# A change to a kernel

A Trainium2 kernel in raw Bass. Each change is traced through the code before it is run; then its result is given, and at the end why.

## The inputs

From the reference program:

~~~python
D_MODEL = 1024
BATCH = 1
SEQ = 1024
DEPTH = 1
DEC_BATCH = 8
DEC_SEQ = 8
PAST_LEN = 4096
PAGE_SIZE = 128
FOX_HEADS = 8
FOX_HEAD_DIM = 64
FOX_WIDTH = FOX_HEADS * FOX_HEAD_DIM
FOX_SCALE = FOX_HEAD_DIM ** -0.5
Q_BLOCK = 128
GLA_HEADS = 4
GLA_DK = D_MODEL // 2 // GLA_HEADS
GLA_DV = D_MODEL // GLA_HEADS
GLA_KW = GLA_HEADS * GLA_DK
GLA_VW = GLA_HEADS * GLA_DV
GLA_RANK = 16
GLA_TAU = 16.0
GLA_CHUNK = 64
EPS = 1e-6
SPLIT_SIZES = (FOX_WIDTH, FOX_WIDTH, FOX_WIDTH, FOX_HEADS, FOX_WIDTH,
               GLA_KW, GLA_KW, GLA_VW, GLA_RANK, GLA_VW,
               D_MODEL, D_MODEL)
SPLIT_POINTS = tuple(int(v) for v in np.cumsum(SPLIT_SIZES)[:-1])
D_IN = int(sum(SPLIT_SIZES))
kernel_name = "fox_gla_parallel_gated_decoder_step"
_drawn_inputs = setup_inputs
def setup_inputs(seed: int = 0) -> dict:
    key = jax.random.key(seed)
    ks = jax.random.split(key, 20)
    n_pages = PAST_LEN // PAGE_SIZE
    n_used = DEC_BATCH * n_pages
    n_phys = n_used + n_used // 4
    f32 = jnp.float32
    nrm = jax.random.normal
    x_prompt = nrm(ks[0], (BATCH, SEQ, D_MODEL), f32)
    x_sample = nrm(ks[1], (DEC_BATCH, DEC_SEQ, D_MODEL), f32)
    cache_k = nrm(ks[2], (DEPTH, n_phys, PAGE_SIZE, FOX_HEADS, FOX_HEAD_DIM), f32)
    cache_v = nrm(ks[3], (DEPTH, n_phys, PAGE_SIZE, FOX_HEADS, FOX_HEAD_DIM), f32)
    cache_logf = jax.nn.log_sigmoid(5.0 + 1.5 * nrm(ks[4], (DEPTH, n_phys, PAGE_SIZE, FOX_HEADS), f32))
    state_gla = 0.5 * nrm(ks[5], (DEPTH, DEC_BATCH, GLA_HEADS, GLA_DK, GLA_DV), f32)
    page_table = jax.random.permutation(ks[6], n_phys)[:n_used].reshape(DEC_BATCH, n_pages).astype(jnp.int32)
    ln_g = 1.0 + 0.05 * nrm(ks[7], (DEPTH, D_MODEL), f32)
    w_in = nrm(ks[8], (DEPTH, D_MODEL, D_IN), f32) * D_MODEL ** -0.5
    fox_b_f = 3.0 + 3.0 * jax.random.uniform(ks[9], (DEPTH, FOX_HEADS), f32)
    q_norm_g = 1.0 + 0.05 * nrm(ks[10], (DEPTH, FOX_HEAD_DIM), f32)
    k_norm_g = 1.0 + 0.05 * nrm(ks[11], (DEPTH, FOX_HEAD_DIM), f32)
    gla_w_a2 = nrm(ks[12], (DEPTH, GLA_RANK, GLA_KW), f32) * GLA_RANK ** -0.5
    gla_b_a = 0.1 * nrm(ks[13], (DEPTH, GLA_KW), f32)
    gla_norm_g = 1.0 + 0.05 * nrm(ks[14], (DEPTH, GLA_DV), f32)
    w_up_a = nrm(ks[15], (DEPTH, FOX_WIDTH, D_MODEL), f32) * FOX_WIDTH ** -0.5
    w_up_b = nrm(ks[16], (DEPTH, GLA_VW, D_MODEL), f32) * GLA_VW ** -0.5
    w_out = nrm(ks[17], (DEPTH, D_MODEL, D_MODEL), f32) * D_MODEL ** -0.5
    return {"x_prompt": x_prompt, "x_sample": x_sample, "cache_k": cache_k, "cache_v": cache_v,
            "cache_logf": cache_logf, "state_gla": state_gla, "page_table": page_table,
            "ln_g": ln_g, "w_in": w_in, "fox_b_f": fox_b_f, "q_norm_g": q_norm_g, "k_norm_g": k_norm_g,
            "gla_w_a2": gla_w_a2, "gla_b_a": gla_b_a, "gla_norm_g": gla_norm_g,
            "w_up_a": w_up_a, "w_up_b": w_up_b, "w_out": w_out}
def setup_inputs(seed=0):
    import zlib
    import numpy as np
    out = dict(_drawn_inputs(seed))
    spreads = {}
    factors = {'cache_logf': 6.767, 'q_norm_g': 8.0, 'gla_norm_g': 3.796}
    for name, (base, spread) in spreads.items():
        noise = np.random.default_rng([zlib.crc32(name.encode()), seed]).standard_normal(out[name].shape)
        drawn = base * np.exp(spread * noise) if base else spread * noise
        out[name] = __import__('jax').numpy.asarray(drawn.astype(out[name].dtype))
    for name, factor in factors.items():
        out[name] = (out[name] * factor).astype(out[name].dtype)
    return out
~~~

## The kernel

This version passes the check below. Parts that the changes do not touch are left out, as marked.

~~~python
from contextlib import ExitStack
import numpy as np
import concourse.bass as bass
from concourse import mybir
F32 = mybir.dt.float32
F32R = mybir.dt.float32r
I32 = mybir.dt.int32
ALU = mybir.AluOpType
ACT = mybir.ActivationFunctionType
AX_X = mybir.AxisListType.X
ds = bass.ds
P = 128
D = 1024
SEQ = 1024
NB, TS = 8, 8
# ... lines 16 to 21 left out
NHP = H // 2
GH, DK, DV = 4, 128, 256
# ... lines 24 to 33 left out
CHUNKS = [(0, 384), (384, 384), (768, 320)]
LASTP = SEQ - CHUNKS[2][0]
TT = SEQ // P
# ... lines 37 to 43 left out
VEC_W = {}
# ... lines 45 to 49 left out
def constants():
# ... lines 51 to 61 left out
    quarter, pair, step = r // 32, r % 32 // TS, r % TS
    ok = (pair < 2) & (s[:, None] // TS == 2 * quarter + pair) & (s[:, None] % TS <= step)
    put("smpmax", np.where(ok, BIG, 0))
    put("smpmin", np.where(ok, -BIG, 0))
    scan = (np.arange(CHUNKS[0][1]) % CH != 0).astype(np.float32)
# ... lines 67 to 78 left out
def sigmoid_act(act, wait, inc, z, g, split=False):
    inc(act.activation(g, z, ACT.Abs), "g_abs")
    wait("g_abs")
    inc(act.activation(g, g, ACT.Exp, scale=-1.0), "g_exp")
    wait("g_exp")
    inc(act.activation(g, g, ACT.Ln, bias=1.0), "g_ln")
    if not split:
        sigmoid_act_end(act, wait, inc, g)
def sigmoid_act_end(act, wait, inc, g):
    wait("g_y")
    inc(act.activation(g, g, ACT.Exp), "g_sig")
def sigmoid_dve(dve, wait, inc, z, g):
    wait("g_ln")
    inc(dve.scalar_tensor_tensor(out=g, in0=z, scalar=0.0, in1=g, op0=ALU.min, op1=ALU.subtract), "g_y")
def fox_gla_step(nc, ins, outs, scratch):
    top = ExitStack()
    with top:
# ... lines 96 to 99 left out
        psum = top.enter_context(nc.psum_tensor("psum", [P, 8 * 512], F32))
        bank = [psum[:, n * 512:(n + 1) * 512] for n in range(8)]
# ... lines 102 to 106 left out
        def vv(name, rows=P, col=0, n=1):
            o, _ = VEC_W[name]
# ... lines 109 to 122 left out
        gates = nc.dram_tensor("tmp_gates", (2 * KT_, P, NT), F32, kind="Internal").ap()
# ... lines 124 to 126 left out
        for kind, x in tile_order() + late:
            sources.append(ins["w_tiles"][w_of["m"] + x if kind == "m" else 4 * NHP + 6 * x + kind])
        sources += [ins["w_up_b"][j] for j in range(KT_)]
        sources += [ins["w_tiles"][4 * NHP + 6 * GH + 2 * KT_ + j] for j in range(KT_)]
        stream = WeightStream(sem, ins["w_tiles"], sources, w_raw, w_hi, w_lo, h_hi, h_lo, bank)
# ... lines 132 to 140 left out
class WeightStream:
    def __init__(self, sem, dram, sources, raw, hi, lo, h_hi, h_lo, bank):
        self.dram, self.sources, self.raw, self.hi, self.lo = dram, sources, raw, hi, lo
        self.h_hi, self.h_lo, self.bank = h_hi, h_lo, bank
# ... lines 145 to 147 left out
        self.hi_set, self.lo_set = sem("w_hi_set"), sem("w_lo_set")
        self.projected = sem("w_projected")
        self.z_read = sem("z_read")
# ... lines 151 to 171 left out
    def load(self, sp, i, n):
        if self.per == 0:
            at = self.base + n + 2
            if at < len(self.sources):
                sp.wait_ge(self.lo_set, upto(0, 0, n + 2, self.base))
                sp.dma_start(self.raw[:], self.sources[at]).then_inc(self.loaded, 16)
# ... lines 178 to 193 left out
    def bank_of(self, n, c):
        return self.bank[self.ring[(3 * n + c) % len(self.ring)]][:, 0:CHUNKS[c][1]]
    def project(self, pe, i, n, c, ks=range(KT_)):
        t0, w = CHUNKS[c]
# ... lines 198 to 201 left out
        out = self.bank_of(n, c)
        for k in ks:
            for a, (wt, h) in enumerate(((self.hi, self.h_hi), (self.hi, self.h_lo), (self.lo, self.h_hi))):
# ... lines 205 to 208 left out
def build_inputs(nc, ins, outs, scratch, sem, sb, bank, con, vec, cc, vv, epsb, gq8, h_hi, h_lo, glr, stream):
    with ExitStack() as ctx:
# ... lines 211 to 228 left out
        x_scaled, x_turned, x_gained, h_hi_set, h_lo_set = (sem(n) for n in
            ("x_scaled", "x_turned", "x_gained", "h_hi_set", "h_lo_set"))
# ... lines 231 to 237 left out
        def tile_of(i, s):
            last = isinstance(i, int) and i == TT // 2
            return i * 2 + s, i, s, NSAMP if last else P, i * (2 * P) + s * P
        def tiles(eng):
# ... lines 242 to 249 left out
        with nc.Block() as block:
            @block.sync
            def _(sp):
# ... lines 253 to 259 left out
                for t, i, s, n, t0 in tiles(sp):
# ... lines 261 to 273 left out
            def _(pool):
# ... lines 275 to 279 left out
            def _(act):
# ... lines 281 to 294 left out
                for t, i, s, n, t0 in tiles(act):
# ... lines 296 to 309 left out
            def _(dve):
# ... lines 311 to 319 left out
                for t, i, s, n, t0 in tiles(dve):
# ... lines 321 to 337 left out
                for c, (t0, n) in enumerate(CHUNKS):
# ... lines 339 to 356 left out
            def _(pe):
# ... lines 358 to 360 left out
                for t, i, s, n, t0 in tiles(pe):
# ... lines 362 to 370 left out
                for c, (t0, n) in enumerate(CHUNKS):
                    for k in range(KT_):
                        for a, (w, h) in enumerate(((w_gate_hi, h_hi), (w_gate_hi, h_lo), (w_gate_lo, h_hi))):
# ... lines 374 to 381 left out
def build_fox(nc, ins, outs, scratch, sem, sb, psum, bank, cc, vv, epsb, gq8, stream, os_fm, q_s, k_s, newb):
# ... lines 383 to 387 left out
    with ExitStack() as ctx:
# ... lines 389 to 408 left out
        names = ("v_turned v_tok_set k_turned k_tok_set squared norm_mm norm_ln norm_inv "
                 "ks_kept g_abs g_exp g_ln g_y g_sig g_used s_mm s_masked s_read exp_set p_turned0 p_turned1 pt0 pt1 pv_mm "
                 "rden_set bc_mm o_scaled o_gated lf_turned2 lf_copied").split()
        S = {n: sem(n) for n in names}
# ... lines 413 to 420 left out
        def W(eng, name, i, per, k):
            eng.wait_ge(S[name], upto(i, per, k))
        def count(m, name):
            m.then_inc(S[name], 1)
        with nc.Block() as block:
            @block.sync
            def _(sp):
# ... lines 428 to 455 left out
            def _(pool):
# ... lines 457 to 467 left out
            def _(act):
# ... lines 469 to 493 left out
                with act.Fori(0, NHP) as i:
                    for n in range(4):
# ... lines 496 to 498 left out
                        for c, (t0, w) in enumerate(CHUNKS):
                            z = stream.bank_of(n, c)
# ... lines 501 to 514 left out
                            if n == G and c == 0:
                                act.wait_ge(stream.projected, stream.chunk(i, n, c))
                                W(act, "g_used", i, 2, 0)
                                sigmoid_act(act, lambda name: W(act, name, i, 3, 1), count, z, eg[:, 0:w])
# ... lines 519 to 524 left out
                    for t in range(TT):
                        if t in (2, 4):
                            c = t // 2
                            sigmoid_act_end(act, lambda name: W(act, name, i, 3, c + 1), count, eg[:, 0:CHUNKS[c][1]])
# ... lines 529 to 535 left out
                        if t in (1, 3):
# ... lines 537 to 539 left out
                            sigmoid_act(act, lambda name: W(act, name, i, 3, c + 1), count, inv[:, c - 1, 0:CHUNKS[c][1]],
                                        eg[:, 0:CHUNKS[c][1]], split=True)
# ... lines 542 to 546 left out
            def _(dve):
# ... lines 548 to 577 left out
                with dve.Fori(0, NHP) as i:
                    for n in range(4):
                        stream.split_lo(dve, i, n)
                        for c, (t0, w) in enumerate(CHUNKS):
                            z = stream.bank_of(n, c)
# ... lines 583 to 603 left out
                            if n == G and c == 0:
                                sigmoid_dve(dve, lambda name: W(dve, name, i, 3, 1), count, z, eg[:, 0:w])
# ... lines 606 to 614 left out
                    for t in range(TT + 1):
# ... lines 616 to 625 left out
                        if t in (1, 3):
                            c = t // 2 + 1
                            w = CHUNKS[c][1]
                            sigmoid_dve(dve, lambda name: W(dve, name, i, 3, c + 1), count, inv[:, c - 1, 0:w], eg[:, 0:w])
                        if t in (2, 4):
                            c = t // 2
                            t0, w = CHUNKS[c]
# ... lines 633 to 655 left out
            def _(pe):
# ... lines 657 to 711 left out
                def norm_sum(i, e):
                    w = CHUNKS[e % 3][1]
# ... lines 714 to 756 left out
SP = HALF // 512
V0, V1, GQ, GK, G0, G1 = range(6)
STAGES = NB + 2
LEAD = 12.0
LIFTED = ("kt", "pt", "pn", "od")
def decode_steps():
    out = []
    for s in range(STAGES):
        a, b = s - 1, s - 2
        has_k, has_a, has_b = s < NB, 0 <= a < NB, 0 <= b < NB
        for m in range(NPG // 4):
            if has_k:
                out += [(("kt", s, 4 * m + j), 0.45) for j in range(4)]
            if m == 0:
                if has_b:
                    out.append((("pt", b, NPG // 4 - 1), 0.25))
                if has_a:
                    out += [(("sc", a, NPG // 4 - 1), 1.0), (("new", a), 0.2), (("soft", a), 0), (("exp", a), 0), (("vn_load", a), 0)]
# ... lines 775 to 781 left out
            if m % 2 == 0 and s:
                out.append((("prep", s * SP + m // 2), 0))
# ... lines 784 to 787 left out
            if has_b:
                out += [((name, b), cost) for at, name, cost in ((1, "out", 0), (2, "od", 0.1)) if at == m]
            if has_a:
                out += [((name, a), cost) for at, name, cost in ((3, "sum", 0), (4, "pn", 0.1), (5, "pnv", 0.2)) if at == m]
    return out
GATES_AT_END = 4
def tile_order():
    out, m = [], 2 * KT_ - GATES_AT_END
    gates = [("m", x) for x in range(m)]
    for i in range(GH):
        mine = gates[m * i // GH:m * (i + 1) // GH]
        out += [(n, i) for n in (V0, V1, GQ, GK, G0)] + mine[:1]
        out += mine[1:] + [(G1, i)] if i < GH - 1 else [(G1, i)] + mine[1:]
    return out
def gla_steps():
    tiles = tile_order()
    at = {tile: n for n, tile in enumerate(tiles)}
    def z(tile):
        return [[(("z", at[tile], c, part), 1.0) for part in range(PARTS)] for c in range(3)]
    def mix(slow, quick):
        out, n = [], len(quick)
        for k, step in enumerate(slow):
            out += [step] + quick[k * n // len(slow):(k + 1) * n // len(slow)]
        return out
    def run_of(run, before):
# ... lines 813 to 825 stand in the diff
        extra |= {(V1, 0, p + 1): [(("vturn", i, 0, p), 0.44)] for p in range(3)}
        extra |= {(GQ, 0, p + 1): [(("vturn", i, 1, p), 0.44)] for p in range(2)}
        extra |= {(G0, 0, p + 1): [(("kturn", i, p), 0.44)] for p in range(3)}
        head, after_k = run_of([(n, i) for n in (V0, V1, GQ, GK)], last)
        body, last = run_of([tile for tile in tiles[at[G0, i]:at[V0, i + 1] if i + 1 < GH else len(tiles)]], after_k)
        cut = next(k for k, (step, _) in enumerate(body) if step == ("z", at[G0, i], 1, 0))
        out.append((("start", i), 0))
        for step in head + body[:cut]:
            out.append(step)
            if step[0][0] == "z":
                n, c, part = step[0][1:]
                out += extra.get((tiles[n][0], c, part), [])
                if states and (n, c) == (at[V0, i], 0):
                    out.append(states.pop(0))
        body = body[cut:]
        cut = next(k for k, (step, _) in enumerate(body) if step[0] == "z" and step[1] == at[G0, i] + 2)
        out += mix([x for t in range(3) for x in chain[t]], body[:cut])
        body = body[cut:]
# ... lines 844 to 854 stand in the diff
    steps, done, placed = [("prep", j) for j in range(SP)] + [("qbd", 0)], LEAD, 0.0
    while placed + gla[0][1] <= done:
        placed += gla[0][1]
        steps.append(gla.pop(0)[0])
    for step, cost in decode:
        steps.append(step)
        done += cost * (work - LEAD) / total
        while gla and placed + gla[0][1] <= done + 0.3:
            placed += gla[0][1]
            steps.append(gla.pop(0)[0])
# ... lines 865 to 871 stand in the diff
    GTS = TT + 1
    NK, NV, SLOTS = 5, 4, 5
    with ExitStack() as ctx:
        wa = sb(ctx, "wa", [P, DK])
        ba = sb(ctx, "ba", [P, 1])
        t1 = sb(ctx, "t1", [P, 384])
        tm = sb(ctx, "tm", [P, 384])
        kdec = sb(ctx, "kdec", [P, NT])
        q_in = sb(ctx, "q_in", [P, NT])
        k_in = sb(ctx, "k_in", [P, NT])
        v_fm = k_in
        b_last = sb(ctx, "b_last", [P, SEQ // CH + NB])
        e_last = sb(ctx, "e_last", [P, SEQ // CH + NB])
        v_tok = sb(ctx, "gv_tok", [P, GTS, DV])
        k_tok = sb(ctx, "gk_tok", [P, GTS, DK])
        gate = sb(ctx, "gate", [P, 2, NT])
        state = sb(ctx, "state", [P, 3, DV])
        att = sb(ctx, "att", [P, P])
        o_n = sb(ctx, "o_n", [P, DV])
        ost = sb(ctx, "ost", [P, 3])
        s0 = sb(ctx, "s0", [P, NB, DV])
# ... lines 893 to 905 left out
        parts = sb(ctx, "parts", [P, SP + 1])
# ... lines 907 to 913 left out
        for names, n in (("dc_mm dc_abs dc_exp dc_ln dc_min dc_y dc_cum", 3), ("v_turned vt_set", 6), ("kd_turned kd_set", 3),
                         ("bl_set", 2), ("eb_set en_set el_set dd_set ed_set ba_set wa_set st_zero", 1), ("kin_set", 3),
                         ("g_abs g_exp g_ln g_y g_sig", 6), ("m_abs m_exp m_ln m_y m_sig", 3), ("g_mul", 6), ("att_mm att_min att_set o_mm", GTS), ("u_mm", TT),
                         ("st_set", 2 * TT), ("ss_set sl_set sr_set on_set ot_mm gated", GTS), ("qd_set", 1), ("kr_set", 1),
# ... lines 918 to 920 left out
            for n_ in names.split():
                per[n_] = n
        S = {n: sem("c_" + n) for n in per}
# ... lines 924 to 932 left out
        steps = schedule()
        tiles = tile_order()
        at = {tile: n for n, tile in enumerate(tiles)}
        m_count = {tile: k for k, tile in enumerate(tile for tile in tiles if tile[0] == "m")}
        def W(eng, name, i, k):
            eng.wait_ge(S[name], upto(i, per[name], k))
        def inc(m, name):
            m.then_inc(S[name], 1)
        def run(eng, handlers):
            for st in steps:
                if st[0] in handlers:
                    handlers[st[0]](*st[1:])
        lift_of, copies = {}, {"act": 0, "dve": 0}
        for st in steps:
# ... lines 947 to 970 left out
        def lift_k(eng, copy, sig, s, p):
            wait_lifted(eng, "kt", s, p)
            W(eng, "sc_mm", 0, s * K_SETS + p // 4 - 1)
            copy(k_t[:, p // 4 % 2, :, p % 4 * PAGE:(p % 4 + 1) * PAGE], quarters(lift_bank("kt", s, p))).then_inc(sig, 1)
        def lift_p(eng, copy, sig, s, g):
            wait_lifted(eng, "pt", s, g)
            W(eng, "pv", 0, s * V_SETS + g - 1)
            copy(p_t[:, g % 2, 0:2 * P], lift_bank("pt", s, g)[:, 0:2 * P]).then_inc(sig, 1)
        rows = [slice(0, HD), slice(HD, P)]
        with nc.Block() as block:
            @block.sync
            def _(sp):
                sp.dma_start(pages[:], ins["page_table"]).then_inc(pg_in, 16)
                sp.wait_ge(pg_in, 16)
                def load(cache, s, p, dst, sig):
                    src = sp.value_load(pages[0:1, s * NPG + p:s * NPG + p + 1], min_val=0, max_val=NPHYS - 1)
                    sp.dma_start(dst, ins[cache][ds(src, 1)].rearrange("o p c -> (o p) c")).then_inc(sig, 16)
# ... lines 988 to 1003 left out
                def z(n, c, part):
                    if c == 1 and part == 1:
# ... lines 1006 to 1010 left out
                run(sp, {"kt": kstep, "pv": vstep, "z": z})
# ... lines 1012 to 1016 left out
            def _(pool):
# ... lines 1018 to 1020 left out
                def prep(j):
# ... lines 1022 to 1024 left out
                        wait_lifted(pool, "pt", (j - SLOTS) // SP, (j - SLOTS) % SP * 2 + 1)
                    s, c = j // SP, j % SP
                    for half in range(2):
                        for h in range(H):
                            r0 = head_row(h, half)
                            src = scratch["bias"][s * H + h:s * H + h + 1, half * HALF + c * 512:half * HALF + (c + 1) * 512]
                            pool.dma_start(sc[r0:r0 + TS, j % SLOTS, :], src.to_broadcast([TS, 512])).then_inc(sc_in[j % SLOTS], 16)
                def vn_load(s):
                    W(pool, "pvn", s, 0)
                    pool.dma_start(vn_raw, outs["v_s"].rearrange("a b t h d -> (a b) t (h d)")[s]).then_inc(vn_in, 16)
                def state_in(i, r):
                    if i:
                        pool.wait_ge(s1_out[r], i * 32)
                    for j in range(2):
                        pool.dma_start(s0[:, r + NHB * j, :], ins["state"][r + NHB * j, i]).then_inc(s0_in[r], 16)
                def att_step(i, t):
                    if t >= TT - NHB:
                        state_in(i, t - (TT - NHB))
                def satt(i):
                    W(pool, "st_set", i, 2 * TT)
                    pool.dma_start(outs["gla_p"][0, 0, i], state[:, 2 * TT % 3, :]).then_inc(st_out, 16)
                def sstate(i, r):
# ... lines 1047 to 1053 stand in the diff
                        W(pool, "m_sig", m_count[tiles[n]], c + 1)
                        pool.dma_start(gates[x, :, t0:t0 + w], tm[:, 0:w]).then_inc(m_out, 16)
                def end(i):
# ... lines 1057 to 1063 stand in the diff
                for r in range(NHB):
                    pool.wait_ge(s1_out[r], GH * 32)
            @block.scalar
            def _(act):
                opened(act, lift_act, *(S[n] for n in ("dc_abs dc_exp dc_ln vt_set kd_set eb_set en_set el_set ed_set g_abs g_exp g_ln g_sig "
                                                       "m_abs m_exp m_ln m_sig ss_set sl_set sr_set qb_set exp2 u_set").split()))
                A = act.activation
                act.wait_ge(pt_zero, 1)
                def copied(out, in_):
                    return A(out, in_, ACT.Copy)
                def qbd(s):
                    W(act, "new_mm", s, 0)
                    act.wait_ge(qbd_zero, 1)
                    now = slice(s * TS, (s + 1) * TS)
                    for half in range(2):
                        inc(copied(q_bd[rows[half], :, 16 + half * TS:16 + (half + 1) * TS], q_s[rows[half], :, now]), "qb_set")
                    inc(copied(kn[:], k_s[:, :, now]), "qb_set")
                def kstep(s, p):
                    if copies_it("act", "kt", s, p):
                        lift_k(act, copied, lift_act, s, p)
                def pstep(s, g):
                    if copies_it("act", "pt", s, g):
                        lift_p(act, copied, lift_act, s, g)
                def exp(s):
                    W(act, "mx3", s, 1)
                    W(act, "dn0", s, 0)
                    for c in range(SP + 1):
                        piece = sc[:, (s * SP + c) % SLOTS, :] if c < SP else sc_new[:, s % 2, 0:TS]
                        inc(A(piece, piece, ACT.Exp, bias=smst[:, 2:3], scale=-1.0, accum_out=parts[:, c:c + 1]), "exp2")
# ... lines 1093 to 1103 left out
                def decay(i, c):
                    w = CHUNKS[c][1]
# ... lines 1106 to 1108 left out
                    W(act, "g_mul", i, 0)
                    inc(A(t1[:, 0:w], bank[2][:, 0:w], ACT.Abs, bias=ba[:]), "dc_abs")
                    W(act, "dc_abs", i, c + 1)
                    inc(A(t1[:, 0:w], t1[:, 0:w], ACT.Exp, scale=-1.0), "dc_exp")
                    W(act, "dc_exp", i, c + 1)
                    inc(A(t1[:, 0:w], t1[:, 0:w], ACT.Ln, bias=1.0), "dc_ln")
                def dec_last(i):
# ... lines 1116 to 1122 left out
                def dec_neg(i):
                    W(act, "v_turned", i, 6)
                    inc(A(k_in[:], kdec[:], ACT.Exp, scale=-1.0 / TAU), "en_set")
                def dec_end(i):
                    W(act, "dd_set", i, 1)
                    inc(A(kdec[:], kdec[:], ACT.Exp, scale=1.0 / TAU), "ed_set")
                def turned(i, dst, half, p, name, mm, k):
                    W(act, mm, i, k + 1)
                    b = bank[(2, 7, 2)[p]]
                    if p < 2:
                        inc(copied(dst[:, 4 * p:4 * p + 4, half * P:(half + 1) * P], b.rearrange("p (t c) -> p t c", t=4)), name)
                    else:
                        inc(copied(dst[0:NSAMP, TT, half * P:(half + 1) * P], b[0:NSAMP, 0:P]), name)
                def vturn(i, n, p):
                    turned(i, v_tok, n, p, "vt_set", "v_turned", 3 * n + p)
                def kturn(i, p):
                    turned(i, k_tok, 0, p, "kd_set", "kd_turned", p)
                def z(n, c, part):
                    if c == 0 and part == 1:
                        stream.split_hi(act, 0, n)
                def evac(n, c):
                    kind, i = tiles[n]
                    w = CHUNKS[c][1]
                    if kind in (G0, G1):
                        e = 3 * (kind - G0) + c
# ... lines 1148 to 1161 stand in the diff
                    inc(A(o_n[:], bank[7][:, DV:2 * DV], ACT.Square, accum_out=ost[:, 0:1]), "ss_set")
                    W(act, "ss_set", i, t + 1)
                    inc(A(ost[:, 1:2], ost[:, 0:1], ACT.Ln, bias=epsb[:], scale=1.0 / DV), "sl_set")
# ... lines 1165 to 1171 stand in the diff
                opened(dve, lift_dve, *(S[n] for n in ("dc_min dc_y dc_cum bl_set dd_set ba_set wa_set st_zero kin_set g_y m_y g_mul att_min "
                                                       "att_set st_set on_set gated qd_set kr_set s1_set s_add n_add "
                                                       "mx1 mx2 mx3 dn0 dn1 dn2 dn3").split()))
                dve.memset(q_bd[:], 0.0).then_inc(qbd_zero, 1)
                dve.memset(wa[:], 0.0).then_inc(wa_zero, 1)
                dve.wait_ge(wa_zero, 1)
                dve.wait_ge(qbd_zero, 1)
                dve.wait_ge(pt_zero, 1)
                T = dve.tensor_tensor
                def kstep(s, p):
                    if copies_it("dve", "kt", s, p):
                        lift_k(dve, dve.tensor_copy, lift_dve, s, p)
                def pstep(s, g):
                    if copies_it("dve", "pt", s, g):
                        lift_p(dve, dve.tensor_copy, lift_dve, s, g)
                def low(s, a, b):
                    return sc_new[:, s % 2, TS + a:TS + b]
                def sstep(s, n):
                    if n % 2:
                        c = n // 2
                        dst = sc[:, (s * SP + c) % SLOTS, :]
# ... lines 1193 to 1212 left out
                def total(s):
                    W(dve, "exp2", s, SP + 1)
                    inc(dve.tensor_reduce(smst[:, 4:5], parts[:], AX_X, ALU.add), "dn0")
# ... lines 1216 to 1239 left out
                def decay(i, c):
                    t0, w = CHUNKS[c]
# ... lines 1242 to 1247 left out
                    inc(T(y, y, t1[:, 0:w], ALU.subtract), "dc_y")
# ... lines 1249 to 1253 left out
                def dec_last(i):
# ... lines 1255 to 1258 left out
                def dec_diff(i):
                    W(dve, "bl_set", i, 2)
                    W(dve, "eb_set", i, 1)
                    W(dve, "en_set", i, 1)
                    T(main, b_last[:, 0:np_].unsqueeze(2).to_broadcast([P, np_, CH]), main, ALU.subtract)
                    inc(T(tail, b_last[:, np_:].unsqueeze(2).to_broadcast([P, NB, TS]), tail, ALU.subtract), "dd_set")
                def z(n, c, part):
                    if c == 0 and part == 1:
                        stream.split_lo(dve, 0, n)
                def evac(n, c):
                    kind, i = tiles[n]
                    t0, w = CHUNKS[c]
                    zb = stream.bank_of(n, c)
                    dve.wait_ge(stream.projected, stream.chunk(0, n, c))
                    if kind in (V0, V1):
                        W(dve, "v_turned", i, 3 * kind)
                        W(dve, "att_mm", i, 0)
                        dve.tensor_copy(v_fm[:, t0:t0 + w], zb).then_inc(stream.z_read, 1)
                    if kind == GQ:
                        W(dve, "eb_set", i, 1)
                        dve.scalar_tensor_tensor(out=q_in[:, t0:t0 + w], in0=zb, scalar=DK ** -0.5, in1=q_in[:, t0:t0 + w],
                                                 op0=ALU.mult, op1=ALU.mult).then_inc(stream.z_read, 1)
                    if kind == GK:
# ... lines 1282 to 1301 stand in the diff
                        dve.wait_ge(stream.z_read, stream.chunk(0, n, c))
                        W(dve, "gated", i, GTS if c == 2 else 3 * c + 3)
                        inc(T(out, out, sig, ALU.mult), "g_mul")
                def att_mask(i, t, w, hi, lo):
                    W(dve, "att_mm", i, t + 1)
                    W(dve, "o_mm", i, t)
                    inc(T(att[0:w], bank[7][0:w, 0:P], cc(hi, w), ALU.min), "att_min")
                    W(dve, "att_min", i, t + 1)
                    inc(T(att[0:w], att[0:w], cc(lo, w), ALU.max), "att_set")
                def att_step(i, t):
                    att_mask(i, t, P, "glamax", "glamin")
                def u_step(i, t):
                    W(dve, "u_mm", i, t + 1)
                    if t == 0:
                        W(dve, "el_set", i, 1)
                        W(dve, "st_zero", i, 1)
                        if i:
                            dve.wait_ge(st_out, i * 16)
                    for j in range(2):
                        c = 2 * t + j
                        W(dve, "st_set", i, c)
                        inc(dve.scalar_tensor_tensor(out=state[:, (c + 1) % 3, :], in0=state[:, c % 3, :], scalar=e_last[:, c:c + 1],
                                                     in1=bank[(2, 7)[j]][:, 0:DV], op0=ALU.mult, op1=ALU.add), "st_set")
                def o_norm(i, t):
                    W(dve, "sr_set", i, t + 1)
                    W(dve, "ot_mm", i, t)
                    inc(dve.tensor_scalar(o_n[:], bank[7][:, DV:2 * DV], ost[:, 2:3], None, ALU.mult), "on_set")
                def og(i, t):
                    W(dve, "ot_mm", i, t + 1)
                    if i:
                        dve.wait_ge(og_out, i * 16)
                    W(dve, "g_mul", i, min(t // 3, 2) + 1)
                    for j in range(2):
                        turned = bank[2][:, DV + j * P:DV + (j + 1) * P]
                        dst = gate[:, j, t * P:min((t + 1) * P, NT)]
                        if t == TT:
                            dst = spread(dst)
                            turned = turned.rearrange("p (r c) -> p r c", r=NHB)[:, :, 0:2 * TS]
                        if j == 0:
                            dve.scalar_tensor_tensor(out=dst, in0=turned, scalar=vv("gla_g", P, j), in1=dst, op0=ALU.mult, op1=ALU.mult)
                        else:
                            inc(dve.tensor_scalar(dst, turned, vv("gla_g", P, j), None, ALU.mult), "gated")
                def satt(i):
                    dve.wait_ge(zero_set, 1)
                    W(dve, "o_mm", i, 0)
                    src = spread(q_in[:, SEQ:NT])
                    for n, pairs in enumerate(((0,), (1,), (0, 1))):
                        for j in pairs:
                            m = dve.tensor_copy(q_sp[:, n, :, j * TS:(j + 1) * TS], src[:, :, j * TS:(j + 1) * TS])
                    inc(m, "qd_set")
                    att_mask(i, TT, NSAMP, "smpmax", "smpmin")
                    W(dve, "su_mm", i, 0)
                    for r in range(NHB):
                        m = dve.tensor_scalar(k_row[:, r, :], k_tok[0:NSAMP, TT, :], cc("rowmask", NSAMP)[:, r:r + 1], None, ALU.mult)
                    inc(m, "kr_set")
                def sstate(i, r):
                    W(dve, "su_mm", i, r + 1)
                    for j in range(2):
                        c = SEQ // CH + r + NHB * j
# ... lines 1361 to 1369 stand in the diff
                MM = pe.matmul
                def kstep(s, p):
                    a = s * NPG + p
                    pe.wait_ge(k_in_page[a % NK], 16 * (a // NK + 1))
                    wait_bank(pe, "kt", s, p)
                    for hp in range(NHP):
                        m = pe.transpose(lift_bank("kt", s, p)[:, hp * P:(hp + 1) * P], k_page[a % NK][:, hp * P:(hp + 1) * P], cc("ident"))
                    m.then_inc(lifted, 1)
                def sstep(s, n):
                    half = n % 2
                    for p in range(4 * n, 4 * n + 4):
                        wait_copied(pe, "kt", s, p)
                    if half == 0:
                        W(pe, "s_add", s, n // 2)
                    if n == 0:
                        W(pe, "qb_set", s, 3)
                        W(pe, "n_add", s, 0)
                    stream.pass_waits(pe)
                    for hp in range(NHP):
                        m = MM(bank[5][32 * hp:32 * hp + 32, :], q_bd[:, hp, 16 * (1 - half):16 * (1 - half) + 32], k_t[:, n % 2, hp, :],
                               start=(half == 0), stop=(half == 1))
                    inc(m, "sc_mm")
# ... lines 1392 to 1438 left out
                def decay(i, c):
                    t0, w = CHUNKS[c]
# ... lines 1441 to 1443 left out
                    W(pe, "gated", i, 0)
                    stream.pass_waits(pe)
                    inc(MM(bank[2][:, 0:w], wa[:], glr[:, t0:t0 + w], start=True, stop=True), "dc_mm")
                def turn(i, src, p, name, done, k):
                    W(pe, done, i, k - 1)
                    if p == 0:
                        W(pe, "dc_min", i, 3)
                        W(pe, "gated", i, 0)
# ... lines 1452 to 1456 left out
                def vturn(i, n, p):
                    pe.wait_ge(stream.z_read, stream.chunk(0, at[(V0, V1)[n], i], 2))
                    W(pe, "vt_set", i, 3 * n + p - 1)
                    turn(i, v_fm, p, "v_turned", "vt_set", 3 * n + p)
                def kturn(i, p):
                    pe.wait_ge(stream.z_read, stream.chunk(0, at[GK, i], 2))
                    W(pe, "vt_set", i, 6)
                    turn(i, kdec, p, "kd_turned", "kd_set", p)
                def z(n, c, part):
                    stream.project(pe, 0, n, c, range(part * KT_ // PARTS, (part + 1) * KT_ // PARTS))
                def att_step(i, t):
# ... lines 1468 to 1474 left out
                def u_step(i, t):
                    W(pe, "att_min", i, t + 1)
                    W(pe, "gated", i, t)
# ... lines 1478 to 1481 left out
                def o_step(i, t):
# ... lines 1483 to 1485 left out
                    MM(o, att[:], v_tok[:, t, :], start=True, stop=False, skip_group_check=True)
# ... lines 1487 to 1491 left out
                def og(i, t):
                    W(pe, "on_set", i, t + 1)
                    stream.pass_waits(pe)
                    for j in range(2):
                        m = pe.transpose(bank[2][:, DV + j * P:DV + (j + 1) * P], o_n[:, j * P:(j + 1) * P], cc("ident"))
                    inc(m, "ot_mm")
                def satt(i):
                    W(pe, "gated", i, TT)
# ... lines 1500 to 1503 left out
                def so(i):
# ... lines 1505 to 1507 left out
                    MM(o, att[0:NSAMP], v_tok[0:NSAMP, TT, :], start=True, stop=False, skip_group_check=True)
# ... lines 1509 to 1516 left out
                def sstate(i, r):
                    W(pe, "s1_set", i, 2 * r)
                    if r == 0:
                        W(pe, "kr_set", i, 1)
                        W(pe, "gated", i, GTS)
# ... lines 1522 to 1526 left out
                run(pe, {"kt": kstep, "sc": sstep, "new": new, "pt": pstep, "pv": vstep, "pn": pn, "pnv": pnv, "od": od, "decay": decay,
                         "vturn": vturn, "kturn": kturn, "z": z, "att": att_step, "u": u_step, "o": o_step, "og": og,
                         "satt": satt, "so": so, "sstate": sstate, "sog": lambda i: og(i, TT)})
def build_merge(nc, ins, outs, scratch, gates, sem, sb, bank, con, cc, stream, os_fm):
# ... lines 1531 to 1533 left out
    with ExitStack() as ctx:
# ... lines 1535 to 1542 left out
        tm = con[:, P:P + 384]
        per = {"m_abs": 3, "m_exp": 3, "m_ln": 3, "m_y": 3, "m_sig": 3, "a_mm": 3, "a_read": 3, "m_set": 3, "m_hi": 3, "m_lo": 3,
               "y_turned": 3, "y_set": 3}
        S = {n: sem("d_" + n) for n in per}
# ... lines 1547 to 1560 left out
        def W(eng, name, i, k):
            eng.wait_ge(S[name], upto(i, per[name], k))
        def inc(m, name):
            m.then_inc(S[name], 1)
# ... lines 1565 to 1569 left out
        with nc.Block() as block:
            @block.sync
            def _(sp):
# ... lines 1573 to 1631 left out
            def _(pool):
                for n in range(NG):
                    for c, (t0, w) in enumerate(CHUNKS):
# ... lines 1635 to 1638 left out
                        pool.dma_start(gates[first + n, :, t0:t0 + w], tm[:, 0:w]).then_inc(m_out, 16)
                for j in range(KT_ - 1):
                    for c, (t0, w) in enumerate(CHUNKS):
# ... lines 1642 to 1646 left out
            def _(act):
                opened(act, *(S[n] for n in ("m_abs", "m_exp", "m_ln", "m_sig", "m_hi")))
                act.activation(fox_o[:, :, SEQ:NT], os_fm[:], ACT.Copy).then_inc(os_in, 1)
                for n in range(NG):
                    for c, (t0, w) in enumerate(CHUNKS):
# ... lines 1652 to 1658 left out
                        sigmoid_act(act, lambda name: W(act, "m" + name[1:], n, c + 1), lambda m, name: inc(m, "m" + name[1:]),
                                    stream.bank_of(n, c), tm[:, 0:w])
                        if c == 0:
                            stream.split_hi(act, 0, n)
                for j in range(KT_):
                    for c, (t0, w) in enumerate(CHUNKS):
# ... lines 1665 to 1668 left out
                for j in range(KT_):
                    s = j % 2
                    for c, (t0, w) in enumerate(CHUNKS):
# ... lines 1672 to 1674 left out
                        act.activation(y_fm[s][:, t0:t0 + w], stream.bank_of(OUT + j, c), ACT.Copy).then_inc(stream.z_read, 1)
# ... lines 1676 to 1678 left out
            def _(dve):
                opened(dve, *(S[n] for n in ("m_y", "a_read", "m_set", "y_set")))
                for n in range(NG):
                    for c, (t0, w) in enumerate(CHUNKS):
# ... lines 1683 to 1685 left out
                        sigmoid_dve(dve, lambda name: W(dve, "m" + name[1:], n, c + 1), lambda m, name: inc(m, "m" + name[1:]),
                                    stream.bank_of(n, c), tm[:, 0:w])
# ... lines 1688 to 1691 left out
                for j in range(KT_):
                    for c, (t0, w) in enumerate(CHUNKS):
# ... lines 1694 to 1725 left out
            def _(pe):
# ... lines 1727 to 1734 left out
                for j in range(KT_):
                    s = (UP + j) % 2
                    pe.wait_ge(up_in[j % 2], 16 * (j // 2 + 1))
                    for c, (t0, w) in enumerate(CHUNKS):
# ... lines 1739 to 1747 left out
                        for k in range(NBR):
                            for a, (wt, v) in enumerate(((stream.hi, o_hi), (stream.hi, o_lo), (stream.lo, o_hi))):
# ... lines 1750 to 1752 left out
                def turn_y(j, tiles):
                    for t in tiles:
# ... lines 1755 to 1781 left out
def diag(flat, step, n):
    return bass.AP(flat.tensor, flat.offset, [list(flat.ap[0]), [step, n], [1, TS]])
# ... lines 1784 to 1786 left out
def kernel(x_prompt, x_sample, cache_k, cache_v, cache_logf, state_gla, page_table, ln_g, w_in, fox_b_f,
           q_norm_g, k_norm_g, gla_w_a2, gla_b_a, gla_norm_g, w_up_a, w_up_b, w_out):
    import concourse.bacc as bacc
    from concourse.bass_utils import run_bass_kernel_spmd as run
# ... lines 1791 to 1793 left out
    at = dict(zip(("fq", "fk", "fv", "ff", "fg", "gq", "gk", "gv", "glr", "gg", "ma", "mb"),
                  np.concatenate([[0], np.cumsum((FW, FW, FW, H, FW, GH * DK, GH * DK, GH * DV, RANK, GH * DV, D))])))
    wo = np.asarray(w_out)[0].reshape(KT_, P, D).transpose(1, 0, 2)
    def tile(name, j):
        if name == "w_out":
            return wo[:, :, j * P:(j + 1) * P]
        c = at[name] + j * P
        return w[:, :, c:c + P]
    order = [(n, j) for j in range(NHP) for n in ("fv", "fk", "fq", "fg")]
    order += [t for g in range(GH) for t in (("gv", 2 * g), ("gv", 2 * g + 1), ("gq", g), ("gk", g),
                                             ("gg", 2 * g), ("gg", 2 * g + 1))]
    order += [(n, j) for j in range(KT_) for n in ("ma", "mb")]
    order += [("w_out", j) for j in (*range(KT_), 0, 1)]
# ... lines 1807 to 1816 left out
    arrays = {
        "x_prompt": x_prompt, "x_sample": x_sample, "const": constants(), "vecs": vecs,
        "w_ff": w[:, :, at["ff"]:at["ff"] + H], "w_lr": w[:, :, at["glr"]:at["glr"] + RANK],
        "w_tiles": np.stack([tile(n, j) for n, j in order]),
# ... lines 1821 to 1829 left out
    for name, a in arrays.items():
        a = f(a)
        feeds[f"in_{name}"] = a
        ins[name] = nc.dram_tensor(f"in_{name}", a.shape, mybir.dt.from_np(a.dtype), kind="ExternalInput").ap()
    for name, shape in _OUTS.items():
        outs[name] = nc.dram_tensor(f"out_{name}", shape, F32, kind="ExternalOutput").ap()
    scratch = {name: nc.dram_tensor(f"tmp_{name}", shape, F32, kind="Internal").ap() for name, shape in
# ... lines 1837 to 1839 left out
    r = run(nc, [feeds], core_ids=[0]).results[0]
# ... lines 1841 to 1843 left out
~~~

## The check

Each version is built for the chip and then run in the instruction-level simulator with its race detector on. The run must end, and the outputs must be finite and agree with the reference within bounds. A version can fail by a data race, a semaphore race, a deadlock, NaN or inf, wrong values, a read of memory that it has not written, or a refusal by the build. The simulator fills memory that was never written with NaN and refuses most reads of bytes that still belong to an earlier tile. The race detector takes semaphore waits and drains, with what follows from them, as order. Queue order serves between TensorE's matmuls and transposes, except in the row-tile case below; on another engine it does not order a compute instruction's write after an earlier compute instruction's read, whatever the distance. It also counts as data races, when nothing orders them, two engines on one PSUM bank and 32-partition quadrant, reads included; two matmuls from different row tiles of one tiling mode into one bank and quadrant; and two Pool instructions in which different Q7 cores both read or both write the same 16 partitions, the cores being counted from each operand's start partition. A wait on an engine's compute instruction covers its earlier compute instructions. Most reads of SBUF or PSUM bytes last written under another tensor's name are refused, padding included.

## Change 1, to the kernel above

~~~diff
--- before.py
+++ after.py
@@ -813,13 +813,16 @@
         out, last = [], before
         for tile in run:
             for c, parts in enumerate(z(tile)):
-                out += parts[:1] + ([(("evac", *last), 0)] if last else []) + parts[1:]
+                out += parts[:1] + ([(("evac", *last), 0)] if last else [])
+                gated = last and tiles[last[0]][0] in (G0, G1, "m")
+                for k, part in enumerate(parts[1:]):
+                    out += [part] + ([((("ev_y", "ev_z")[k], *last), 0)] if gated and k < 2 else [])
                 last = (at[tile], c)
         return out, last
     out, states, last = [], [], None
     for i in range(GH):
-        chain = [[((name, i, t), cost) for name, cost in (("att", 0.3), ("u", 0.55), ("o", 1.0), ("og", 0.25))] for t in range(TT)]
-        sample = [(("satt", i), 0.3), (("so", i), 1.3), (("sog", i), 0.25)]
+        chain = [[((name, i, t), cost) for name, cost in (("att", 0.3), ("u", 0.55), ("o", 1.0), ("on", 0), ("og", 0.25))] for t in range(TT)]
+        sample = [(("satt", i), 0.3), (("so", i), 1.3), (("son", i), 0), (("sog", i), 0.25)]
         extra = {(V0, 1, 0): [(("decay", i, 0), 0.7)], (V0, 1, 2): [(("decay", i, 1), 0.7)], (V0, 2, 0): [(("decay", i, 2), 0.7)],
                  (V0, 2, 2): [(("dec_last", i), 0)], (GQ, 0, 3): [(("vturn", i, 1, 2), 0.44), (("dec_neg", i), 0)],
                  (GQ, 1, 1): [(("dec_diff", i), 0)], (GQ, 1, 3): [(("dec_end", i), 0)]}
@@ -844,11 +847,11 @@
         if i < GH - 1:
             out += mix([x for t in range(3, TT) for x in chain[t]] + sample, body)
         else:
-            cut = next(k for k, (step, _) in enumerate(body) if step == ("evac", at[G1, i], 2))
+            cut = next(k for k, (step, _) in enumerate(body) if step == ("ev_z", at[G1, i], 2))
             out += mix([x for t in range(3, TT) for x in chain[t]] + sample, body[:cut])
             out += mix(body[cut:], [(("sstate", i, r), 0.55) for r in range(NHB)])
         states = [(("sstate", i, r), 0.55) for r in range(NHB)]
-    return out + [(("evac", *last), 0)]
+    return out + [((name, *last), 0) for name in ("evac", "ev_y", "ev_z")]
 def schedule():
     decode, gla = decode_steps(), gla_steps()
     total, work = sum(c for _, c in decode), sum(c for _, c in gla)
@@ -865,7 +868,7 @@
     steps += [step for step, _ in gla]
     order = tile_order()
     for i in range(GH):
-        last = max(k for k, step in enumerate(steps) if step == ("sog", i) or step[0] == "evac" and order[step[1]] in ((G0, i), (G1, i)))
+        last = max(k for k, step in enumerate(steps) if step == ("sog", i) or step[0] == "ev_z" and order[step[1]] in ((G0, i), (G1, i)))
         steps.insert(last + 1, ("end", i))
     return steps
 def build_gla(nc, ins, outs, scratch, gates, sem, sb, psum, bank, cc, vv, epsb, stream, os_fm, q_s, k_s, newb, glr):
@@ -1047,7 +1050,7 @@
                     W(pool, "s1_set", i, 2 * r + 2)
                     for j in range(2):
                         pool.dma_start(outs["gla_s"][0, r + NHB * j, i], s0[:, r + NHB * j, :]).then_inc(s1_out[r], 16)
-                def evac(n, c):
+                def gate_out(n, c):
                     kind, x = tiles[n]
                     if kind == "m":
                         t0, w = CHUNKS[c]
@@ -1057,7 +1060,7 @@
                     W(pool, "gated", i, GTS)
                     W(pool, "g_mul", i, 6)
                     pool.dma_start(scratch["ogla"][i], gate[:]).then_inc(og_out, 16)
-                run(pool, {"prep": prep, "vn_load": vn_load, "att": att_step, "satt": satt, "sstate": sstate, "evac": evac, "end": end})
+                run(pool, {"prep": prep, "vn_load": vn_load, "att": att_step, "satt": satt, "sstate": sstate, "ev_z": gate_out, "end": end})
                 pool.wait_ge(m_out, 16 * 3 * len(m_count))
                 pool.wait_ge(st_out, GH * 16)
                 pool.wait_ge(og_out, GH * 16)
@@ -1148,14 +1151,22 @@
                         act.wait_ge(stream.projected, stream.chunk(0, n, c))
                         W(act, "dc_y", i, 3)
                         W(act, "g_mul", i, e)
-                        sigmoid_act(act, lambda name: W(act, name, i, e + 1), inc, stream.bank_of(n, c), t1[:, 0:w])
+                        sigmoid_act(act, lambda name: W(act, name, i, e + 1), inc, stream.bank_of(n, c), t1[:, 0:w], split=True)
                     if kind == "m":
                         x = m_count[tiles[n]]
                         act.wait_ge(stream.projected, stream.chunk(0, n, c))
                         if 3 * x + c:
                             act.wait_ge(m_out, 16 * (3 * x + c))
                         sigmoid_act(act, lambda name: W(act, "m" + name[1:], x, c + 1), lambda m, name: inc(m, "m" + name[1:]),
-                                    stream.bank_of(n, c), tm[:, 0:w])
+                                    stream.bank_of(n, c), tm[:, 0:w], split=True)
+                def ev_y(n, c):
+                    kind, i = tiles[n]
+                    w = CHUNKS[c][1]
+                    if kind == "m":
+                        x = m_count[tiles[n]]
+                        sigmoid_act_end(act, lambda name: W(act, "m" + name[1:], x, c + 1), lambda m, name: inc(m, "m" + name[1:]), tm[:, 0:w])
+                    else:
+                        sigmoid_act_end(act, lambda name: W(act, name, i, 3 * (kind - G0) + c + 1), inc, t1[:, 0:w])
                 def ostat(i, t):
                     W(act, "o_mm", i, t + 1)
                     W(act, "ot_mm", i, t)
@@ -1165,7 +1176,7 @@
                     W(act, "sl_set", i, t + 1)
                     inc(A(ost[:, 2:3], ost[:, 1:2], ACT.Exp, scale=-0.5), "sr_set")
                 run(act, {"qbd": qbd, "kt": kstep, "pt": pstep, "pn": pn, "exp": exp, "out": out, "decay": decay, "dec_last": dec_last,
-                          "dec_neg": dec_neg, "dec_end": dec_end, "vturn": vturn, "kturn": kturn, "z": z, "evac": evac, "o": ostat,
+                          "dec_neg": dec_neg, "dec_end": dec_end, "vturn": vturn, "kturn": kturn, "z": z, "evac": evac, "ev_y": ev_y, "o": ostat,
                           "so": lambda i: ostat(i, TT)})
             @block.vector
             def _(dve):
@@ -1282,20 +1293,30 @@
                         W(dve, "ed_set", i, 1)
                         inc(T(k_in[:, t0:t0 + w], zb, k_in[:, t0:t0 + w], ALU.mult), "kin_set")
                         T(kdec[:, t0:t0 + w], zb, kdec[:, t0:t0 + w], ALU.mult).then_inc(stream.z_read, 1)
+                def ev_y(n, c):
+                    kind, i = tiles[n]
+                    w = CHUNKS[c][1]
+                    zb = stream.bank_of(n, c)
                     if kind == "m":
                         x = m_count[tiles[n]]
                         sigmoid_dve(dve, lambda name: W(dve, "m" + name[1:], x, c + 1), lambda m, name: inc(m, "m" + name[1:]), zb, tm[:, 0:w])
                         W(dve, "m_y", x, c + 1)
                         dve.sem_inc(stream.z_read, 1)
+                    else:
+                        sigmoid_dve(dve, lambda name: W(dve, name, i, 3 * (kind - G0) + c + 1), inc, zb, t1[:, 0:w])
+                def ev_z(n, c):
+                    kind, i = tiles[n]
+                    t0, w = CHUNKS[c]
+                    zb = stream.bank_of(n, c)
                     if kind in (G0, G1):
                         e = 3 * (kind - G0) + c
                         sig, out = t1[:, 0:w], gate[:, kind - G0, t0:t0 + w]
-                        sigmoid_dve(dve, lambda name: W(dve, name, i, e + 1), inc, zb, sig)
                         W(dve, "g_sig", i, e + 1)
                         if i:
                             dve.wait_ge(og_out, i * 16)
                     if kind == G0:
                         inc(T(out, zb, sig, ALU.mult), "g_mul")
+                        W(dve, "g_mul", i, e + 1)
                         dve.sem_inc(stream.z_read, 1)
                     if kind == G1:
                         T(sig, zb, sig, ALU.mult).then_inc(stream.z_read, 1)
@@ -1361,9 +1382,9 @@
                         inc(dve.scalar_tensor_tensor(out=s0[:, r + NHB * j, :], in0=s0[:, r + NHB * j, :], scalar=e_last[:, c:c + 1],
                                                      in1=bank[(2, 7)[j]][:, 0:DV], op0=ALU.mult, op1=ALU.add), "s1_set")
                 run(dve, {"sum": total, "kt": kstep, "pt": pstep, "sc": sstep, "soft": soft, "od": od, "start": start,
-                          "decay": decay, "dec_last": dec_last, "dec_diff": dec_diff, "z": z, "evac": evac, "att": att_step,
-                          "u": u_step, "o": o_norm, "og": og, "satt": satt,
-                          "sstate": sstate, "so": lambda i: o_norm(i, TT), "sog": lambda i: og(i, TT)})
+                          "decay": decay, "dec_last": dec_last, "dec_diff": dec_diff, "z": z, "evac": evac, "ev_y": ev_y, "ev_z": ev_z, "att": att_step,
+                          "u": u_step, "on": o_norm, "og": og, "satt": satt,
+                          "sstate": sstate, "son": lambda i: o_norm(i, TT), "sog": lambda i: og(i, TT)})
             @block.tensor
             def _(pe):
                 opened(pe, lifted, *(S[n] for n in ("dc_mm v_turned kd_turned att_mm o_mm u_mm ot_mm su_mm sc_mm new_mm pv pvn").split()))
~~~

### Trace

1. Hunks in order.
 - `run_of`: after a chunk of kind G0, G1 or "m", `evac` is followed by `ev_y` and `ev_z`, placed behind the next chunk's z parts 1 and 2.
 - `chain` and `sample` gain `on` and `son`.
 - The last head's `cut` is keyed on `ev_z`; the tail returns all three names.
 - `schedule`: `end` is placed after the last `ev_z` or `sog`.
 - Pool: `evac` becomes `gate_out`, run at `ev_z` (tm, m_sig, m_out).
 - ACT: the sigmoid is split; the final Exp moves to `ev_y` (t1, tm, g_y/g_sig, m_y/m_sig).
 - DVE: sigmoid_dve moves to `ev_y`, the gate products to `ev_z`; `W(dve, "g_mul", i, e + 1)` is added before `sem_inc`.
 - DVE table: `o_norm` moves from `o`/`so` to `on`/`son` (o_n, ost, bank 7).

2. List building. `extra` names part 3 at `(GQ, 0, 3)`, so a chunk has at least four parts, and `parts[1:]` reaches k = 0 and 1. With four parts a chunk after a gated one reads z0, evac, z1, ev_y, z2, ev_z, z3: seven entries. On the first trip `last` is None, so `gated` is None and nothing is added. `tiles` in `gla_steps` is bound before the call. For V0 to GK `gated` is false, so `ev_y` never meets those kinds. The tail's last tile is an "m" (head 3 ends with `mine[1:]`: 12 gates, three per head, two left over), so the unconditional three names fit.

3. Does each cut still find its entry? `("z", at[G0, i], 1, 0)` is unchanged. In head 3, G1 is followed by an "m" tile, so `("ev_z", at[G1, 3], 2)` stands in that tile's chunk 0 after z2. It is in the body, so `next` succeeds.

4. All engines walk one `steps` list. The deadlock question is whether any wait needs an increment from a later step, or a cycle inside one step. For a gate chunk:
 - ACT `evac` runs Abs, Exp, Ln behind `projected` and `W(act, "g_mul", i, e)`. The previous chunk's `ev_z` is earlier in the list.
 - DVE `ev_y` waits g_ln, given in `evac`.
 - ACT `ev_y` waits g_y from DVE in the same step; DVE does not wait back there.
 - DVE `ev_z` waits g_sig, given earlier.
 Between evac and ev_y stands z part 1, where ACT runs `split_hi` and DVE `split_lo` for c = 0. Their bodies are left out. In the list, ACT's split precedes its `ev_y` and DVE's split precedes its own, so a wait of the lo split on the hi split is met without the sigmoid.

5. Does the projection wait for its own evacuation? Ring length and the wait in `project` are left out. The old order already put z(j+1, part 0) before evac j, so at least two banks are in turn. With two, chunk j+2 needs z_read of j. For G kinds that comes in `ev_z` j, after part 2 of j+1 and before part 0 of j+2. For "m" it comes in `ev_y`. No cycle forms.

6. The mixes, and `gated` against `g_mul`. The first mix for head i has slow = 15 entries (att, u, o, on, og for t = 0..2). Quick is five chunks (G0 c1, c2 and one "m" tile), 35 entries. Slow k is followed by quick[k*35//15:(k+1)*35//15]: att gets 0..1, u 2..3, o 4..6, on 7..8, then og. `ev_z` of (G0, 0) is quick[5], behind `o`, so `og(i, 0)`, which does `W(dve, "g_mul", i, 1)`, finds its increment earlier. The ev_z of G0 c1 and c2 are quick[12] and [19], before the second mix, which holds t = 3 onward and needs g_mul 2 and 3.

7. The reverse direction: G1's `ev_z` waits `gated` 3, 6 and GTS = 9 on DVE itself. For i < 3, slow is 5*5+4 = 29 and quick 9 chunks = 63. `ev_z`(G1, 1) is quick[61]; og for t = 5 is slow[14], which lands before quick[30]. Chunk 2 goes into the next head's V0 c0, after `sog`. For head 3, quick is 21 + 5 = 26 entries; `ev_z`(G1, 1) is quick[19], behind slow[22], past slow[14]. Chunk 0 needs only t = 0..2, from the first mix. Chunk 2 comes after all of slow. All close.

8. t1 between heads: could `decay(i+1, 0)` write t1 before G1 c2 has finished? `decay` sits at (V0, 1, 0); `ev_z`(G1, 2) sits after (V0, 0, 2). ACT also has `W(act, "g_mul", i, 0)`, i.e. 6i increments. Inside a head, Abs of chunk e waits g_mul e, which comes after DVE's last read of t1: in G1 the second product reads `sig` and increments g_mul. Ordered.

9. tm: ACT `evac` of the next "m" chunk waits `m_out, 16 * (3 * x + c)`. Pool issues that DMA at `ev_z` after `m_sig`. The next evac lies behind that step, so neither reuse nor a stall appears. DVE's tm access precedes m_y, which ACT waits before Exp.

10. z_read and the bank. In "m", z_read rises after `W(dve, "m_y", ...)`, and ACT's Abs read of the bank precedes m_y. In G0 the last reader is `T(out, zb, sig)`; the added g_mul wait stands before `sem_inc`, so PE gets the bank only after the product has completed. The Trainium skill says a sequencer instruction does not wait for earlier engine instructions to complete, so this wait also puts the increment behind earlier DVE ones. G1 attaches its increment to the first product, the only one that reads zb. One increment per chunk remains, in chunk order.

11. Bank 7 with `on` later than `o`. ACT's Square reads bank[7][DV:2DV] after o_mm. DVE reads it in `on` after `W(dve, "sr_set", i, t + 1)`, so the two reads are ordered by ss, sl, sr. May PE write bank 7 in the gap? PE's chain order is att, u, o, og, and `og` waits `on_set` t+1 before transposing; att of t+1 comes after that. The entries mixed between are z projections and decode steps, whose bank lists are partly left out; the printed score uses bank 5. `sstate` of a head follows `sog`, which runs through the same on_set wait.

12. ost and o_n: ACT's next `ostat` waits ot_mm t, which follows PE's on_set wait and so DVE's read of ost[:, 2:3]. DVE's `on` waits ot_mm t before rewriting o_n, and follows ACT's write through sr_set. The old relation holds.

13. `end`: it comes after the last `sog` or G0/G1 `ev_z`. Pool waits gated GTS and g_mul 6, both earlier. The next head's first `ev_z` waits og_out, whose DMA is issued in that earlier `end`. `sstate(i, r)` interleaves with V0 c0; DVE's `ev_y` and `ev_z` there touch t1, gate and the ring bank, not s0 or banks 2 and 7.

14. Names and operands: no tile is new, and the ACT and DVE operands are those of the old instructions. PE has no `on`, `ev_y` or `ev_z` handler and needs none. The lift assignment lines (947 to 970) are left out; the printed lines give no reason for them to depend on the renamed steps.

15. Weighing: no fault was found. The riskiest access is DVE's `T(out, zb, sig, ALU.mult)` in `ev_z`, reading a PSUM bank one z part after its sigmoid began. It is closed by `W(dve, "g_mul", i, e + 1)` before `sem_inc`, with the list order of step 5. The remaining doubt is the left-out split and lift lines. A pass is expected.

Verdict before the run: it passes the check (chance of passing: 86 in 100).

### Result

The version passed the check.

## Why change 1 passed

A near version failed with a data race:

~~~text
PsumBankConflict: PSUM bank conflict (core 0): PE WRITE(psum) and the earlier DVE READ(psum) both use PSUM bank 0, partitions 0-31, and nothing orders them: the earlier instruction is DVE instruction #569 and engine PE is only synchronized with DVE instructions through #567.
Prior Instruction I-14053 : DVE TensorTensor wait:S[c_g_sig]>=2 out=[dt.float32@gate_set:[[2176, 128], [1, 384]]] in=[dt.float32@psum_set:[[4096, 128], [1, 384]], dt.float32@t1_set:[[384, 128], [1, 384]]] op=AluOpType.mult  update:S[c_g_mul]++1
[cut]
~~~

From that version to this one:

~~~diff
--- before.py
+++ after.py
@@ -1317,4 +1317,5 @@
                     if kind == G0:
                         inc(T(out, zb, sig, ALU.mult), "g_mul")
+                        W(dve, "g_mul", i, e + 1)
                         dve.sem_inc(stream.z_read, 1)
                     if kind == G1:
~~~

The riskiest spot is the release of the projection bank in DVE's `ev_z` for G0. The product `inc(T(out, zb, sig, ALU.mult), "g_mul")` reads the bank through `zb`. The release is a separate `dve.sem_inc(stream.z_read, 1)`, which is not attached to that product. The Trainium skill's PSUM page says that a sequencer instruction waits only for earlier instructions to be dispatched, so such an increment can fire while the read is in flight. `W(dve, "g_mul", i, e + 1)` holds the increment until the product has completed.

The near version lacks that one line. Its message names the DVE TensorTensor that waits `c_g_sig` at 2, multiplies and updates `c_g_mul`: the G0 product of chunk 0, width 384. PE then writes PSUM bank 0 while synchronized with DVE only through #567, and the read is #569.

In the kernel before the change the same pair stood without the new wait. There `sigmoid_dve` and the product ran in one `evac`, next to each other. What ordered PE behind the product there is not settled by the printed lines. G1 needs no such line, because its `z_read` increment is attached to the product that reads `zb`.

On a chip. No chip run of this version is shown, and a pass in the simulator leaves that open.

The trace in hindsight. The forecast was right. Step 10 decided it: it named the added `g_mul` wait before `sem_inc` as what lets PE take the bank only after the product, and the near run confirms that.

One count is false. Step 15 puts the product "one z part after its sigmoid began". The sigmoid begins with ACT's Abs in `evac`, and z parts 1 and 2 both stand between `evac` and `ev_z`, so the distance is two parts; it is one part only from DVE's `ev_y`. The verdict does not rest on this count.

Steps 5, 11 and 14 rested partly on left-out lines (ring length, bank lists, lift assignment). The pass settles those doubts for the simulator.

To carry over. When a change moves the last read of a PSUM bank, together with the standalone semaphore increment that releases the bank, to a new place in the order, check that a wait that covers that read's completion or an explicit drain stands before the increment, or that the increment is attached to the read or to a later compute instruction of the same engine, unless other waits already order the bank's next writer behind the read.
